# A change to a kernel

A Trainium2 kernel in Tile. Each change is traced through the code before it is run; then its result is given, and at the end why.

## The inputs

From the reference program:

~~~python
D_MODEL = 1024
BATCH = 1
SEQ = 256
DEPTH = 2
N_MIXERS = 2
N_A = (DEPTH + 1) // N_MIXERS
N_B = DEPTH // N_MIXERS
S5_WIDTH = D_MODEL
S5_GROUP = 16
S5_GROUPS = S5_WIDTH // S5_GROUP
S5_STATE = 64
S5_CHUNK = 128
S5_DT_MIN = 1e-3
S5_DT_MAX = 1e-1
N_HEADS = 8
HEAD_DIM = D_MODEL // N_HEADS
ATTN_WIDTH = N_HEADS * HEAD_DIM
MOBA_BLOCK = 256
MOBA_TOPK = 3
Q_BLOCK = 128
ROPE_THETA = 500000.0
ROT_DIM = HEAD_DIM // 4
D_FF = 2816
MACARON_WEIGHT = 0.5
EPS = 1e-6
kernel_name = 'hybrid_s5_moba_macaron'
_drawn_inputs = setup_inputs
def setup_inputs(seed: int = 0) -> dict:
    key = jax.random.key(seed)
    ks = jax.random.split(key, 24)
    f32 = jnp.float32
    nrm = lambda k, shape, scale: jax.random.normal(k, shape, f32) * scale
    x = nrm(ks[0], (BATCH, SEQ, D_MODEL), 1.0)
    ffn_norm = 1.0 + nrm(ks[1], (DEPTH, 2, D_MODEL), 0.02)
    ffn_w_gate = nrm(ks[2], (DEPTH, 2, D_MODEL, D_FF), D_MODEL ** -0.5)
    ffn_w_up = nrm(ks[3], (DEPTH, 2, D_MODEL, D_FF), D_MODEL ** -0.5)
    ffn_w_down = nrm(ks[4], (DEPTH, 2, D_FF, D_MODEL), D_FF ** -0.5)
    mix_norm = 1.0 + nrm(ks[5], (DEPTH, D_MODEL), 0.02)
    s5_w_in = nrm(ks[6], (N_A, D_MODEL, S5_WIDTH), D_MODEL ** -0.5)
    s5_a_re = -0.5 + nrm(ks[7], (N_A, S5_GROUPS, S5_STATE), 0.01)
    s5_a_im = math.pi * jnp.arange(S5_STATE, dtype=f32)[None, None, :] + nrm(ks[8], (N_A, S5_GROUPS, S5_STATE), 0.01)
    s5_log_dt = jax.random.uniform(ks[9], (N_A, S5_GROUPS), f32, math.log(S5_DT_MIN), math.log(S5_DT_MAX))
    s5_b_re = nrm(ks[10], (N_A, S5_GROUPS, S5_STATE, S5_GROUP), (2 * S5_GROUP) ** -0.5)
    s5_b_im = nrm(ks[11], (N_A, S5_GROUPS, S5_STATE, S5_GROUP), (2 * S5_GROUP) ** -0.5)
    s5_c_re = nrm(ks[12], (N_A, S5_GROUPS, S5_GROUP, S5_STATE), S5_STATE ** -0.5)
    s5_c_im = nrm(ks[13], (N_A, S5_GROUPS, S5_GROUP, S5_STATE), S5_STATE ** -0.5)
    s5_d = nrm(ks[14], (N_A, S5_WIDTH), 1.0)
    s5_w_glu = nrm(ks[15], (N_A, S5_WIDTH, S5_WIDTH), S5_WIDTH ** -0.5)
    s5_w_out = nrm(ks[16], (N_A, S5_WIDTH, D_MODEL), S5_WIDTH ** -0.5)
    moba_w_qkv = nrm(ks[17], (N_B, D_MODEL, 3 * ATTN_WIDTH), D_MODEL ** -0.5)
    moba_q_norm = 1.0 + nrm(ks[18], (N_B, HEAD_DIM), 0.02)
    moba_k_norm = 1.0 + nrm(ks[19], (N_B, HEAD_DIM), 0.02)
    moba_w_out = nrm(ks[20], (N_B, ATTN_WIDTH, D_MODEL), ATTN_WIDTH ** -0.5)
    return {'x': x, 'ffn_norm': ffn_norm, 'ffn_w_gate': ffn_w_gate, 'ffn_w_up': ffn_w_up,
            'ffn_w_down': ffn_w_down, 'mix_norm': mix_norm, 's5_w_in': s5_w_in,
            's5_a_re': s5_a_re, 's5_a_im': s5_a_im, 's5_log_dt': s5_log_dt,
            's5_b_re': s5_b_re, 's5_b_im': s5_b_im, 's5_c_re': s5_c_re, 's5_c_im': s5_c_im,
            's5_d': s5_d, 's5_w_glu': s5_w_glu, 's5_w_out': s5_w_out,
            'moba_w_qkv': moba_w_qkv, 'moba_q_norm': moba_q_norm, 'moba_k_norm': moba_k_norm,
            'moba_w_out': moba_w_out}
def setup_inputs(seed=0):
    import zlib
    import numpy as np
    out = dict(_drawn_inputs(seed))
    spreads = {}
    factors = {'ffn_norm': 3.451,
     'mix_norm': 5.563,
     's5_a_re': 8.0,
     's5_b_re': 2.82,
     's5_b_im': 2.855,
     's5_c_re': 2.825,
     's5_c_im': 2.855,
     'moba_q_norm': 8.0,
     'moba_k_norm': 8.0}
    for name, (base, spread) in spreads.items():
        noise = np.random.default_rng([zlib.crc32(name.encode()), seed]).standard_normal(out[name].shape)
        drawn = base * np.exp(spread * noise) if base else spread * noise
        out[name] = __import__('jax').numpy.asarray(drawn.astype(out[name].dtype))
    for name, factor in factors.items():
        out[name] = (out[name] * factor).astype(out[name].dtype)
    return out
~~~

## The kernel

This version passes the check below. Parts that the changes do not touch are left out, as marked.

~~~python
import math
from contextlib import ExitStack
import numpy as np
import concourse.bass as bass
import concourse.tile as tile
from concourse import mybir
from concourse._compat import with_exitstack
F32 = mybir.dt.float32
F32R = mybir.dt.float32r
AF = mybir.ActivationFunctionType
OP = mybir.AluOpType
AX = mybir.AxisListType
# ... lines 13 to 27 left out
class Stream:
# ... lines 29 to 84 left out
    def pump(self, n=1):
        while n > 0 and self.can() and self.old(self.halves[self.ns][0]):
            self.split()
            n -= 1
    def get(self, u, i):
        s = self.first[u] + i
        while self.ns <= s:
            assert self.can(), (s, self.ns, self.nd)
            self.split()
        return self.hl[s][:2]
    def release(self, u, i):
        s = self.first[u] + i
        self.slots.append(self.hl.pop(s)[2])
@with_exitstack
def trunk_kernel(ctx: ExitStack, tc, x, ffn_norm, ffn_w_gate, ffn_w_up, ffn_w_down, mix_norm,
# ... lines 100 to 108 left out
    sp = ctx.enter_context(tc.tile_pool(name="small", bufs=2))
    fp = ctx.enter_context(tc.tile_pool(name="ffn", bufs=2))
    pp = ctx.enter_context(tc.tile_pool(name="ps", bufs=1, space=bass.MemoryType.PSUM))
    dp = ctx.enter_context(tc.tile_pool(name="scratch", bufs=1, space=bass.MemoryType.DRAM))
    def psM():
        return pp.tile([128, 512], F32, name="pM", tag="M", bufs=2)
    def psR():
        return pp.tile([128, 512], F32, name="pR", tag="R", bufs=2)
    def psA(i):
        return pp.tile([128, 512], F32, name=f"pA{i}", tag=f"A{i}", bufs=1)
    mm = nc.tensor.matmul
    NB = 8
# ... lines 121 to 125 left out
    where = {}
    GAIN = {"f00": None, "f01": 8, "f10": 16, "f11": 24, "s5": 32, "moba": 40}
    def add(key, load, gains=None):
        where[key] = len(units)
# ... lines 130 to 132 left out
        def f(t):
            v = t.rearrange("p (k c) -> p k c", c=512)
            cs = slice(j * 256, (j + 1) * 256)
            for k in range(0, 4, step):
                if ahead:
                    ahead.pop(0)()
                r = slice(a * 512 + k * 128, a * 512 + (k + step) * 128)
                for o, w in ((0, ffn_w_gate), (256, ffn_w_up)):
                    nc.sync.dma_start(v[:, k:k + step, o:o + 256],
                                      w[l, i, r, cs].rearrange("(k p) c -> p k c", p=128))
        return f
    def ld_rows(w, r0):
        def f(t):
            nc.sync.dma_start(t.rearrange("p (k c) -> p k c", c=1024),
                              w[r0:r0 + 256, :].rearrange("(k p) c -> p k c", p=128))
        return f
    def ld_cols(w, r0, c0):
        def f(t):
            nc.sync.dma_start(t.rearrange("p (k c) -> p k c", c=512),
                              w[r0:r0 + 512, c0:c0 + 512].rearrange("(k p) c -> p k c", p=128))
# ... lines 153 to 162 left out
        for nh in range(2):
# ... lines 164 to 190 left out
    ident = cst[:, 0:128]
# ... lines 192 to 224 left out
    st = Stream(nc, units, rp, hp)
    gT = cp.tile([128, 48], F32, name="gT")
    st.gT = gT
    def gains():
        ps = psR()
        nc.tensor.transpose(ps[:, 0:32], gn, ident[0:32, 0:32])
# ... lines 231 to 234 left out
    def more_gains():
        ps = psR()
        nc.tensor.transpose(ps[:, 0:16], gm2, ident[0:16, 0:16])
        nc.vector.tensor_copy(gT[:, 32:48], ps[:, 0:16])
    X = {}
    XP = [xp]
    Rr = {}
    def rsq(o, v, n):
# ... lines 243 to 246 left out
        nc.gpsimd.tensor_scalar(e, e, -0.5, 1.5, op0=OP.mult, op1=OP.add)
# ... lines 248 to 255 left out
    def prep(t, n, ph, sq=True):
        if (ph, "x") not in X:
            X.clear()
            X[ph, "x"] = True
            X["h"], X["l"] = home(XP[0], ph)
        hh = h[t][:, n * 512:(n + 1) * 512]
        ps = psR()
        pv = ps.rearrange("p (k c) -> p k c", c=128)
        for k in range(4):
            nc.tensor.transpose(pv[:, k, :], hh[:, k * 128:(k + 1) * 128], ident)
        xh, xl = (X[p][:, n * 4:n * 4 + 4, t * 128:t * 128 + 128] for p in "hl")
        nc.scalar.activation(xh, pv, AF.Copy)
        nc.vector.tensor_tensor(xl, pv, xh.bitcast(F32), op=OP.subtract)
        if sq:
            squares(t, n)
    def squares(t, n):
# ... lines 272 to 276 left out
        if n == 1:
            v = sp.tile([128, 1], F32, name="ms", tag="ms", bufs=4)
            nc.gpsimd.tensor_tensor(v, SS[t][:, 0:1], SS[t][:, 1:2], op=OP.add)
            nc.gpsimd.tensor_scalar(v, v, 1.0 / D, EPS, op0=OP.mult, op1=OP.add)
            r = sp.tile([128, 1], F32, name="rr", tag="rr", bufs=4)
            rsq(r, v, 1)
            Rr[t] = r
    RP = [None]
    def diag_of_r():
        for t in range(2):
            Rr["diag", t] = RP[0].tile([128, 128], F32, name="rdiag", tag="rdiag", bufs=2)
            nc.vector.tensor_scalar(Rr["diag", t], ident, Rr[t], None, op0=OP.mult)
    def rows_of_r():
        ps = psR()
        for t in range(2):
            mm(ps[:, t * 128:(t + 1) * 128], ones, Rr["diag", t], start=True, stop=True)
        Rr["row"] = RP[0].tile([128, 256], F32, name="rrow", tag="rrow", bufs=1)
        nc.vector.tensor_copy(Rr["row"], ps[:, 0:256])
    def finish(t, n, acc, scale):
        hh = h[t][:, n * 512:(n + 1) * 512]
        nc.vector.scalar_tensor_tensor(hh, acc, scale, hh, op0=OP.mult, op1=OP.add)
    def boundary(nxt, parts, acc, scale, mid=None, pumps=()):
        if nxt is not None and nxt[0] == "f":
            order = [(0, 0), (1, 0), (0, 1), (1, 1)]
        else:
            order = [(0, 0), (0, 1), (1, 0), (1, 1)]
        for i in range(2):
            for part in parts[:-1]:
                part(*order[i])
            if mid is not None and i == 0:
                mid()
        for i, (t, n) in enumerate(order):
            for part in parts[-1:] if i < 2 else parts:
                part(t, n)
            finish(t, n, acc[2 * t + n], scale)
            if nxt is None:
                store(t, n)
            elif i:
                prep(*order[i - 1], nxt)
            if i in pumps:
                st.pump()
    def entry_hooks(ph):
        return {2: [lambda: prep(1, 1, ph)]}
    def mm3(o, xh, xl, wh, wl, start, stop):
        mm(o, xh, wh, start=start, stop=False)
        mm(o, xh, wl, start=False, stop=False)
        mm(o, xl, wh, start=False, stop=stop)
    def product(o, t, uA, uB, hooks, pumps=(1, 5)):
        for k in range(8):
            for f in hooks.get(k, ()):
                f()
            u = (uA, uB)[k // 4]
            wh, wl = st.get(u, (k % 4) // 2)
            c = slice((k % 2) * 512, (k % 2) * 512 + 512)
            ts = slice(t * 128, t * 128 + 128)
            mm3(o, X["h"][:, k, ts], X["l"][:, k, ts], wh[:, c], wl[:, c], k == 0, k == 7)
            if k % 2:
                if k in pumps:
                    st.pump()
                if t == 1:
                    st.release(u, (k % 4) // 2)
    def bank_mm(acc, t, n, lh, ll, u, kks, first, last, tail=1):
        for kk in kks:
            wh, wl = st.get(u, kk)
            c = slice(n * 512, n * 512 + 512)
            xh, xl = (a[:, kk, t * 128:t * 128 + 128] for a in (lh, ll))
            o, stop = acc[2 * t + n], last and kk == kks[-1]
            mm(o, xh, wh[:, c], start=first and kk == kks[0], stop=False)
            mm(o, xh, wl[:, c], start=False, stop=False)
            w = 512 // tail
            for a in range(0, 512, w):
                mm(o[:, a:a + w], xl, wh[:, n * 512 + a:n * 512 + a + w], start=False, stop=stop)
# ... lines 349 to 354 left out
    def ffn(tag, nxt, hooks, fill, to_rows, to_columns):
        V = nc.vector
        acc = [None] * 4
        AT, AC = {}, {}
        def gu(j, t, hooks):
            us = [where[tag, "g", j, a] for a in range(2)]
            ps = psM()
            ts = slice(t * 128, t * 128 + 128)
            for k in range(8):
                for fn in hooks.get(k, ()):
                    fn()
                fill(0.7)
                wh, wl = st.get(us[k // 4], (k % 4) // 2)
                c = slice((k % 2) * 512, (k % 2) * 512 + 512)
                mm3(ps, X["h"][:, k, ts], X["l"][:, k, ts], wh[:, c], wl[:, c], k == 0, k == 7)
                if k % 2:
                    if k < 7 and (j, t, k) != (L, 1, 5):
                        st.pump()
                    if t == 1:
                        st.release(us[k // 4], (k % 4) // 2)
            gated(j, t, ps)
        def gu0():
            us = [where[tag, "g", 0, a] for a in range(2)]
            pt = [psA(2 * t) for t in range(2)]
            for q in range(4):
                u = us[q // 2]
                for t in range(2):
                    for f in hooks.get((q, t), ()):
                        f()
                    ts = slice(t * 128, t * 128 + 128)
                    fill(1.4)
                    wh, wl = st.get(u, q % 2)
                    for i, (part, w) in enumerate((("h", wh), ("l", wh), ("h", wl))):
                        for k in range(2):
                            mm(pt[t], X[part][:, 2 * q + k, ts], w[:, k * 512:k * 512 + 512],
                               start=q + i + k == 0, stop=q + i + k == 6)
                st.release(u, q % 2)
            return pt
        def gated(j, t, ps, pumps=1):
            sg = fp.tile([128, 512], F32, name="sg", tag="gr", bufs=2)[:, 0:256]
            nc.scalar.activation(sg, ps[:, 0:256], AF.Silu, scale=Rr[t])
            if (j, t) != (L, 1):
                st.pump(pumps)
            AC[t] = fp.tile([128, 256], F32, name="act", bufs=2)
            V.scalar_tensor_tensor(AC[t], ps[:, 256:512], Rr[t], sg, op0=OP.mult, op1=OP.mult)
        def tr(j, t):
            if t == 0:
                AT[j] = []
                for i, n in enumerate(("ah", "al")):
                    o = AO[2 * i + j % 2]
                    a2 = fp.tile([128, 640], F32R, name=n, bufs=2)
                    AT[j].append(a2[:, o:o + 512].rearrange("p (f c) -> p f c", c=256))
            ps = psR()
            pv = ps[:, 0:256].rearrange("p (f c) -> p f c", c=128)
            a = AC.pop(t)
            for f in range(2):
                nc.tensor.transpose(pv[:, f, :], a[:, f * 128:(f + 1) * 128], ident)
            ah, al = (x[:, :, t * 128:t * 128 + 128] for x in AT[j])
            nc.scalar.activation(ah, pv, AF.Copy)
            V.tensor_tensor(al, pv, ah.bitcast(F32), op=OP.subtract)
        def dn(j, f):
            u = where[tag, "d", j]
            for t in range(2):
                for n in range(2):
                    if j == 0 and f == 0:
                        acc[2 * t + n] = psA(2 * t + n)
                    bank_mm(acc, t, n, *AT[j], u, [f], j == 0 and f == 0, False)
                    fill(0.7)
                if t == 1:
                    st.release(u, f)
                st.pump()
# ... lines 426 to 437 left out
        def part(j, f):
            return lambda t, n: bank_mm(acc, t, n, *AT[j], where[tag, "d", j], [f], False, (j, f) == (L, 1))
        boundary(nxt, [part(L - 1, 1), part(L, 0), part(L, 1)], acc, 0.5, lambda: tr(L, 1))
        st.release(where[tag, "d", L - 1], 1)
        for i in range(2):
            st.release(where[tag, "d", L], i)
    def ffn_w(tag, nxt, entry):
        V = nc.vector
        acc = [None] * 4
        AT = {}
        def gu(j, f, hooks):
            us = [where[tag, "g", j, a] for a in range(2)]
            ps = psM()
            for k in range(8):
                for fn in hooks.get(k, ()):
                    fn()
                wh, wl = st.get(us[k // 4], (k % 4) // 2)
                xh, xl = X["h"][:, k, :], X["l"][:, k, :]
                for i in range(2):
                    c = (k % 2) * 512 + i * 256 + f * 128
                    o = ps[:, i * 256:(i + 1) * 256]
                    a, b = wh[:, c:c + 128], wl[:, c:c + 128]
                    mm(o, a, xh, start=k == 0 and i == 0, stop=False, skip_group_check=True)
                    mm(o, a, xl, start=False, stop=False, skip_group_check=True)
                    mm(o, b, xh, start=False, stop=k == 7, skip_group_check=True)
                if k % 2:
                    if k < 7 and (j, f, k) not in ((0, 0, 1), (L, 1, 5)):
                        st.pump()
                    if f == 1:
                        st.release(us[k // 4], (k % 4) // 2)
            return ps
        def act(j, f, ps):
            gr = fp.tile([128, 2, 256], F32, name="gr", bufs=2)
            V.tensor_tensor(gr, ps.rearrange("p (i c) -> p i c", i=2),
                            Rr["row"][:, None, :].to_broadcast([128, 2, 256]), op=OP.mult)
            sg = fp.tile([128, 256], F32, name="sg", bufs=1)
            nc.scalar.activation(sg, gr[:, 0, :], AF.Silu)
            if (j, f) != (L, 1):
                st.pump()
            a = fp.tile([128, 256], F32, name="act", bufs=2)
            V.tensor_tensor(a, gr[:, 1, :], sg, op=OP.mult)
            if f == 0:
                AT[j] = []
                for i, n in enumerate(("ah", "al")):
                    o = AO[2 * i + j % 2]
                    a2 = fp.tile([128, 640], F32R, name=n, bufs=2)
                    AT[j].append(a2[:, o:o + 512].rearrange("p (f c) -> p f c", c=256))
            ah, al = (x[:, f, :] for x in AT[j])
            nc.scalar.activation(ah, a, AF.Copy)
            V.tensor_tensor(al, a, ah.bitcast(F32), op=OP.subtract)
        def dn(j, f):
            u = where[tag, "d", j]
            for t in range(2):
                for n in range(2):
                    if j == 0 and f == 0:
                        acc[2 * t + n] = psA(2 * t + n)
                    bank_mm(acc, t, n, *AT[j], u, [f], j == 0 and f == 0, False, 2 if t + n == 2 else 1)
                if t == 1:
                    st.release(u, f)
                st.pump()
        L = NJ - 1
        for j in range(NJ):
            if j == 0:
                hooks = {}
                for k, fn in zip((0, 0, 2, 3, 4), (lambda: None, lambda: None, diag_of_r, lambda: warm(AF.Silu), rows_of_r)):
                    hooks.setdefault(k, []).append(fn)
                p0 = gu(0, 0, entry)
                hooks[4].append(lambda: act(0, 0, p0))
                p1 = gu(0, 1, hooks)
# ... lines 507 to 513 left out
        def part(j, f):
            return lambda t, n: bank_mm(acc, t, n, *AT[j], where[tag, "d", j], [f], False, (j, f) == (L, 1))
        boundary(nxt, [part(L - 1, 1), part(L, 0), part(L, 1)], acc, 0.5)
        st.release(where[tag, "d", L - 1], 1)
        for i in range(2):
            st.release(where[tag, "d", L], i)
    def tables(tp):
        V, P = nc.vector, nc.gpsimd
# ... lines 522 to 525 left out
        def ts(o, a, s1, s2, op0, op1, eng=V):
# ... lines 527 to 531 left out
        TT = T("tt", 2, 4, 4, 2, 16)
# ... lines 533 to 555 left out
        ps = psR()
        nc.tensor.transpose(ps[:, 0:32], scn[:, 0, :], ident[0:32, 0:32])
        nc.tensor.transpose(ps[:, 32:64], scn[:, 1, :], ident[0:32, 0:32])
        nc.tensor.transpose(ps[:, 64:96], dtb.rearrange("q g p -> q (g p)"), ident[0:32, 0:32])
# ... lines 560 to 562 left out
        i2 = ident[0:32, 0:32].rearrange("p (g n) -> p g n", g=2)
        V.reduce_sum(gm, i2, axis=AX.X)
        i16 = tp.tile([32, 16], F32, name="i16")
        P.tensor_tensor(i16, i2[:, 0], i2[:, 1], op=OP.add)
# ... lines 567 to 572 left out
        nc.scalar.activation(rho, are, AF.Exp, scale=4.0)
        yield
        ps = psR()
        nc.tensor.transpose(ps[0:32, 0:32], dnat, ident[0:32, 0:32])
# ... lines 577 to 586 left out
        def e_init(hf):
            qs = slice(16 * hf, 16 * hf + 16)
# ... lines 589 to 592 left out
        def e_step(m, q0=0, nq=16, part=None):
# ... lines 594 to 600 left out
            if part != 0:
                tt(o[:, 0], u[:, 0], v[:, 1], OP.subtract)
                tt(o[:, 1], u[:, 1], v[:, 0], OP.add)
# ... lines 604 to 610 left out
        pt(den, e0, e1, OP.add)
        pt(aim, ai, dt, OP.mult)
        pts(q, aim, 1.0 / TWO_PI, OP.mult, MAGIC, OP.add)
        pts(q, q, MAGIC, OP.subtract)
# ... lines 615 to 617 left out
        for k, c in enumerate((c1, c2, c3)):
            pts(e0, q, c, OP.mult)
            pt(y, y if k else aim, e0, OP.subtract)
        pts(y, y, 0.5, OP.mult)
        pt(y2, y, y, OP.mult)
        for k, n in enumerate(range(15, 1, -2)):
            if k:
                pt(sc, sc, cf7[:, k, :, None].to_broadcast([128, 2, 32]), OP.add)
# ... lines 626 to 628 left out
        pts(sc, sc, 1.0, OP.add)
        pt(sn, sn, y, OP.mult)
        rden = T("rden", 32)
        def dbl(s_o, c_o, s_i, c_i):
# ... lines 633 to 635 left out
            pts(c_o, e1, -2.0, OP.mult, 1.0, OP.add)
# ... lines 637 to 646 left out
        def cm(o, x, y):
            pt(u2, lt[:, :, :, x], lt[:, None, 0, :, y].to_broadcast([128, 2, 32]), OP.mult)
            pt(w2, lt[:, :, :, x], lt[:, None, 1, :, y].to_broadcast([128, 2, 32]), OP.mult)
            pt(lt[:, 0, :, o], u2[:, 0], w2[:, 1], OP.subtract)
            pt(lt[:, 1, :, o], u2[:, 1], w2[:, 0], OP.add)
# ... lines 652 to 655 left out
        pts(y, lr, -1.0, OP.add)
        pt(e0, y, ar, OP.mult)
        pt(e1, li, ai, OP.mult)
        pt(e0, e0, e1, OP.add)
# ... lines 660 to 662 left out
        pt(e0, e0, e1, OP.subtract)
# ... lines 664 to 683 left out
        def b_all(k):
# ... lines 685 to 688 left out
            else:
                u, v = (z.rearrange("p (i b x) -> p i b x", b=8, i=2) for z in (z0, z1))
                o = cb.rearrange("p b m i q n -> p b m i (q n)")[:, :, 1]
                tt(o[:, :, 0], u[:, 0], v[:, 1], OP.subtract)
                tt(o[:, :, 1], u[:, 1], v[:, 0], OP.subtract)
        def c_tr(i, a):
            ps = psR()
            for b in range(4):
                nc.tensor.transpose(ps[0:64, b * 128:(b + 1) * 128], cn[:, i, 4 * a + b, :], ident)
            pv = ps[0:64].rearrange("p (b q g n) -> p b q g n", b=4, g=2, n=16)
            for g in range(2):
                nc.scalar.activation(cb[g * 64:(g + 1) * 64, 4 * a:4 * a + 4, 0, i], pv[:, :, :, g, :], AF.Copy)
        HALF = [slice(0, 64), slice(64, 128)]
# ... lines 702 to 706 left out
        def sums(b, i):
# ... lines 708 to 713 left out
            tt(ZC[b][:, :, i, :, 16:80], x, y, (OP.subtract, OP.add)[i])
        def spread(b):
            d_diag(b)
            tv, mv = (o.rearrange("p i q s g n -> p (i q) s g n") for o in (TT, MPs[b % 2]))
            zv = ZC[b].rearrange("p m i q (s n) -> p m (i q) s n", n=16)
            for g, r in enumerate(HALF):
                nc.scalar.activation(tv[r, :, :, g, :], zv[r, 0, :, 1:5], AF.Copy)
                nc.scalar.activation(mv[r, :, :, g, :], zv[r, 1, :, 1:5], AF.Copy)
# ... lines 722 to 724 left out
        def t1_tab(b, i):
            t1 = tp.tile([128, 4, 128], F32, name="t1", tag="n0", bufs=2)
            ps = psR()
            for q4 in range(4):
                nc.tensor.transpose(ps[:, q4 * 128:(q4 + 1) * 128],
                                    MPs[b % 2][:, i, q4].rearrange("p s g n -> p (s g n)"), ident)
            nc.scalar.activation(t1.rearrange("p q c -> p (q c)"), ps, AF.Copy)
            nc.gpsimd.dma_start(dA[b][:, i * 512:(i + 1) * 512], t1.rearrange("p q c -> p (q c)"))
# ... lines 733 to 737 left out
        def t3_tab(b):
            t3 = t3s[b % 2]
            ps = psR()
            zc = ZC.pop(b)
            pk = ps[0:32, 0:256].rearrange("p (q t c) -> p q t c", q=4, c=16)
            for qq in range(4):
                for i in range(2):
                    mm(ps[0:32, qq * 64:(qq + 1) * 64], MPs[b % 2][:, i, qq, 3].rearrange("p g n -> p (g n)"),
                       zc[:, 0, i, qq, 0:64], start=qq == 0 and i == 0, stop=False, skip_group_check=True)
            mm(pk[:, :, 0, :], ident[0:32, 0:32], DG.pop(b), start=False, stop=True, skip_group_check=True)
            tv = t3.rearrange("p q t (g c) -> p q t g c", c=16)
            for s in range(4):
                for g in range(2):
                    nc.scalar.activation(tv[32 * s:32 * s + 32, :, s:4, g, :], pk[:, :, 0:4 - s, :], AF.Identity,
                                         scale=gm[:, g:g + 1])
            nc.gpsimd.dma_start(dB[b][:, 1024:1536], t3.rearrange("p q t c -> p (q t c)"))
        work = []
        def add_e(hf, b=None):
            at = E_AT
            for i, (c, f) in enumerate(((0.6, (e_init, hf)), (0.5, (e_step, 1)), (0.6, (e_step, 2)), (0.8, (e_step, 4)),
                         (1.4, (e_step, 8)), (1.3, (e_step, 16, 0, 16, 0)), (0.9, (e_step, 16, 0, 16, 1)),
                         (1.3, (e_step, 32, 0, 8, 0)), (0.9, (e_step, 32, 0, 8, 1)),
                         (1.3, (e_step, 32, 8, 8, 0)), (0.9, (e_step, 32, 8, 8, 1)), (0.0, (e_store, hf)))):
                if b is not None and i == 3:
                    add_spread(b)
                work.append((c, at, f, (), -4))
        def add_spread(b):
            work.append((0.0, B_AT, (spread, b), [(t3_tab, b), (t1_tab, b, 0), (t1_tab, b, 1)], 3 * (b - 1)))
        add_e(0)
        for k, w in enumerate((1.2, 1.2, 1.4)):
            work.append((w, B_AT, (b_all, k), (), -4))
        for b in range(NB):
            for w, f in ((1.2, (muls, b, 0)), (None, b - 1), (1.2, (muls, b, 1)), (0.7, (sums, b, 0)), (0.7, (sums, b, 1))):
                if w is not None:
                    work.append((w, B_AT, f, (), 0))
                elif b:
                    add_spread(b - 1)
        add_e(1, NB - 1)
        later = [(C_AT + 1.4 * k, c_tr) + divmod(k, 2) for k in range(4)]
        done = [-4]
        dma = list(zip(LOADS, loads))
        credit, then = 0.0, slot[0]
        while work or later or dma:
            now = slot[0]
            credit, then = min(credit + DENSE * (now - then), 1.5), now
            while dma and dma[0][0] <= now:
                dma.pop(0)[1]()
            if later and later[0][0] <= now:
                f = later.pop(0)
                f[1](*f[2:])
                done[0] += 1
            while work and work[0][1] <= now and credit >= work[0][0] and done[0] >= work[0][4]:
                w, _, f, pe, _ = work.pop(0)
                f[0](*f[1:])
                credit -= w
                t = max([now + LAG] + [a[0] + PACE for a in later])
                later += [(t + PACE * k,) + a for k, a in enumerate(pe)]
# ... lines 795 to 808 stand in the diff
        nc.sync.dma_start(TE[b], dE[b // 4].rearrange("p (i q c) -> p i q c", i=2, c=65)[:, :, (b % 4) * 4:(b % 4) * 4 + 4])
    def ld_b(b):
        TB[b] = LP[0].tile([128, 1536], F32, name="TB", bufs=3)
        nc.sync.dma_start(TB[b], dB[b])
    def s5(nxt, entry):
        V, P = nc.vector, nc.gpsimd
# ... lines 815 to 845 stand in the diff
            pv = [wp.tile([128, 2, 4, 64], F32, name=f"pv{i}", bufs=1) for i in range(2)]
            zi = wp.tile([128, 2, 4, 65], F32, name="zi", bufs=1)
            zo = wp.tile([128, 2, 4, 65], F32, name="zo", bufs=2)
            hr = wp.tile([128, 2, 4, 64], F32, name="hr", bufs=2)
            def bc(a, lo):
                return a[:, :, :, lo:lo + 64].to_broadcast([128, 2, 4, 64])
# ... lines 852 to 859 stand in the diff
                                     zi[:, i].rearrange("p q c -> p (q c)"), 0.0, op0=OP.mult, op1=OP.add)
            z = zo[:, :, :, 0:64]
            P.tensor_tensor(pv[0], z, bc(ec, 0), op=OP.mult)
            P.tensor_tensor(pv[1], z, bc(es, 0), op=OP.mult)
# ... lines 864 to 876 stand in the diff
                ld_e(b + 2)
        def y_out(b):
            tb = TB.pop(b)
            v2 = tb[:, 0:1024].rearrange("p (i q c) -> p i q c", i=2, c=128)
# ... lines 881 to 913 stand in the diff
            wh, wl = st.get(u, b % 2)
            for o in os:
                d = acc[o // 2][:, (o % 2) * 256:(o % 2) * 256 + 256]
                c = slice(o * 128, o * 128 + 128)
                mm(d, wh[:, c], gh, start=b == 0 and o % 2 == 0, stop=False, skip_group_check=True)
                mm(d, wh[:, c], gl, start=False, stop=False, skip_group_check=True)
# ... lines 920 to 926 stand in the diff
            nc.scalar.activation(sg, acc[i].rearrange("p (a c) -> p a c", a=2), AF.Sigmoid)
            g = gf[i]
            V.tensor_tensor(g, g, sg, op=OP.mult)
            gh, gl = (GT[p][:, 2 * i:2 * i + 2, :] for p in "hl")
            V.tensor_copy(gh, g)
            V.tensor_tensor(gl, g, gh.bitcast(F32), op=OP.subtract)
        def so(b, t, n, last=False):
            u = where["so", b]
            if b == 0:
# ... lines 936 to 967 stand in the diff
            gate(i)
        for b in range(2):
            for t in range(2):
                for n in range(2):
                    so(b, t, n)
                if t == 1:
                    for i in range(2):
                        st.release(where["so", b], i)
                st.pump(2 - b * t)
        boundary(nxt, [lambda t, n: so(2, t, n), lambda t, n: so(3, t, n, True)], acc, 1.0, pumps=(1, 2))
        for b in (2, 3):
            for i in range(2):
                st.release(where["so", b], i)
        XP[0] = xp
    def moba(nxt):
        V, P = nc.vector, nc.gpsimd
        SCL = 128 ** -0.5
        with tc.tile_pool(name="moba", bufs=1) as wp:
            gq = wp.tile([128, 2, 128], F32, name="gq")
            for i, g in enumerate((moba_q_norm, moba_k_norm)):
                nc.sync.dma_start(gq[:, i, :], bass.AP(tensor=g.tensor, offset=g.offset,
                                                       ap=[[0, 128], [1, 128]]))
            vs = [wp.tile([128, D], F32, name=f"vs{t}") for t in range(2)]
            oa = wp.tile([128, 4224], F32R, name="oa")
            oh, ol = (oa[:, OO + 2048 * i:OO + 2048 * i + 2048].rearrange("p (k c) -> p k c", c=256)
                      for i in range(2))
            qkT, QS, QN, SC, PR, PT = {}, {}, {}, {}, {}, {}
            def chunk(kind, hh, t, hooks):
                uA, uB = where[kind, hh, 0], where[kind, hh, 1]
                ps = psM()
                product(ps, t, uA, uB, hooks)
                if kind == "v":
                    nc.scalar.activation(vs[t][:, hh * 512:(hh + 1) * 512], ps, AF.Identity, scale=Rr[t])
                    return
                qs = fp.tile([128, 512], F32, name="qs", tag="gr", bufs=2)
                nc.scalar.activation(qs, ps, AF.Identity, scale=Rr[t])
                ss = wp.tile([128, 4], F32, name="qss", bufs=2)
                sq = wp.tile([128, 128], F32, name="qsq", bufs=1)
                for i in range(4):
                    nc.scalar.activation(sq, qs[:, i * 128:(i + 1) * 128], AF.Square, accum_out=ss[:, i:i + 1])
                P.tensor_scalar(ss, ss, 1.0 / 128, EPS, op0=OP.mult, op1=OP.add)
                rs = wp.tile([128, 4], F32, name="qrs", bufs=2)
                rsq(rs, ss, 4)
                QS[kind, hh, t] = (qs, rs)
            def rope(kind, hh, t):
                qs, rs = QS.pop((kind, hh, t))
                qn = wp.tile([128, 4, 128], F32, name="qn", bufs=2)
# ... lines 1015 to 1021 left out
                m = [wp.tile([128, 4, 16], F32, name=f"rp{i}", bufs=1) for i in range(4)]
# ... lines 1023 to 1026 left out
                V.tensor_tensor(x1, m[0], m[1], op=OP.subtract)
                V.tensor_tensor(x2, m[2], m[3], op=OP.add)
                QN[kind, hh, t] = qn
            def qk_tr(kind, hh, t):
                if t == 0:
                    qkT[kind, hh] = wp.tile([128, 4, 256], F32, name=kind + "T", bufs=2)
                qn = QN.pop((kind, hh, t))
                ps = psR()
                pv = ps.rearrange("p (i c) -> p i c", c=128)
                for i in range(4):
                    nc.tensor.transpose(pv[:, i, :], qn[:, i, :], ident)
                nc.scalar.activation(qkT[kind, hh][:, :, t * 128:(t + 1) * 128], pv, AF.Copy)
            def scores(hd):
                hh, i = divmod(hd, 4)
                q, k = qkT["q", hh], qkT["k", hh]
                ps = psA(i)
                mm(ps[:, 0:128], q[:, i, 0:128], k[:, i, 0:128], start=True, stop=True)
                mm(ps[:, 128:384], q[:, i, 128:256], k[:, i, 0:256], start=True, stop=True)
                dv = ps.rearrange("p (a c) -> p a c", c=256)[:, :, 0:128]
                V.tensor_tensor(dv, dv, cmask[:, None, :].to_broadcast([128, 2, 128]), op=OP.add)
                mx = wp.tile([128, 2], F32, name="mx", bufs=3)
                V.reduce_max(mx[:, 0:1], ps[:, 0:128], axis=AX.X)
                V.reduce_max(mx[:, 1:2], ps[:, 128:384], axis=AX.X)
                V.tensor_scalar(mx, mx, -SCL, None, op0=OP.mult)
                SC[hd] = (ps, mx)
            def expo(hd):
                ps, mx = SC.pop(hd)
                pr = wp.tile([128, 384], F32, name="pr", bufs=4)
                sm = wp.tile([128, 2], F32, name="sm", bufs=4)
                nc.scalar.activation(pr[:, 0:128], ps[:, 0:128], AF.Exp, bias=mx[:, 0:1], scale=SCL,
                                     accum_out=sm[:, 0:1])
                nc.scalar.activation(pr[:, 128:384], ps[:, 128:384], AF.Exp, bias=mx[:, 1:2], scale=SCL,
# ... lines 1059 to 1065 left out
            def p_tr(hd):
                pr, _ = PR.pop(hd)
                ps = psR()
                for i in range(3):
                    nc.tensor.transpose(ps[:, i * 128:(i + 1) * 128], pr[:, i * 128:(i + 1) * 128], ident)
                PT[hd] = wp.tile([128, 384], F32, name="pT", bufs=7)
                nc.scalar.activation(PT[hd], ps[:, 0:384], AF.Copy)
            def p_v(hd):
                p = PT.pop(hd)
                ps = psR()
                c = slice(hd * 128, hd * 128 + 128)
                mm(ps[:, 0:256], vs[0][:, c], p[:, 0:256], start=True, stop=False)
                mm(ps[:, 128:256], vs[1][:, c], p[:, 256:384], start=False, stop=True)
                nc.scalar.activation(oh[:, hd, :], ps[:, 0:256], AF.Copy)
                V.tensor_tensor(ol[:, hd, :], ps[:, 0:256], oh[:, hd, :].bitcast(F32), op=OP.subtract)
            plan = {}
            def at(slot, fn, *a):
                plan.setdefault(divmod(slot, 4), []).append(lambda: fn(*a))
# ... lines 1084 to 1093 left out
            for i, (kind, hh, t) in enumerate(prods):
                hooks = {2 * s + 1: plan.get((i, s), []) for s in range(4)}
                if i == 0:
                    hooks.update(entry_hooks("moba"))
                chunk(kind, hh, t, hooks)
            acc = [None] * 4
            def mo(b, t, n, last=False):
                u = where["mo", b]
                if b == 0:
                    acc[2 * t + n] = psA(2 * t + n)
                bank_mm(acc, t, n, oh[:, 2 * b:2 * b + 2, :], ol[:, 2 * b:2 * b + 2, :], u, [0, 1], b == 0, last)
            for b in range(2):
                for t in range(2):
                    for n in range(2):
                        mo(b, t, n)
                    if t == 1:
                        for i in range(2):
                            st.release(where["mo", b], i)
                    for fn in plan.get((12, 2 * b + t), []):
# ... lines 1113 to 1115 left out
                    st.pump(2)
            boundary(nxt, [lambda t, n: mo(2, t, n), lambda t, n: mo(3, t, n, True)], acc, 1.0)
            for b in (2, 3):
                for i in range(2):
                    st.release(where["mo", b], i)
    pre = []
    tab = tables(tabp) if "s5" in phases else iter(())
# ... lines 1123 to 1127 left out
    st.clock = clock
    for u in range(RAW):
        st.issued[u] = -100.0
    def fill(dt):
# ... lines 1132 to 1134 left out
        while extra and slot[0] > extra[0][0]:
            extra.pop(0)[1]()
    def quarter(q, mid=lambda: None):
        if not X:
            X[phases[0], "x"] = True
            X["h"], X["l"] = home(XP[0], phases[0])
        pv = [psA(1 + 2 * k)[:, 0:256] for k in range(2)]
        for k in range(2):
            for t in range(2):
                c = (2 * q + k) * 128
                nc.tensor.transpose(pv[k][:, t * 128:(t + 1) * 128].rearrange("p (s i) -> p i s", s=4),
                                    xn[t][:, c:c + 128], ident)
            if k == 0:
                mid()
        for k in range(2):
            g = gT[:, 2 * q + k:2 * q + k + 1]
            xh, xl = (X[p][:, 2 * q + k, :] for p in "hl")
            nc.scalar.activation(xh, pv[k], AF.Identity, scale=g)
            nc.vector.scalar_tensor_tensor(xl, pv[k], g, xh.bitcast(F32), op0=OP.mult, op1=OP.subtract)
    def busy(n):
        ps = psR()
        for _ in range(n):
            mm(ps[:, 0:128], ones, ones, start=True, stop=True)
    ss4 = sp.tile([128, 2, 2], F32, name="ss4", tag="ss4", bufs=1)
    v2, rn, r2 = (sp.tile([128, 2], F32, name=n, tag=n, bufs=1) for n in ("ms2", "rn2", "rr2"))
# ... lines 1160 to 1163 left out
    def factors():
        nc.gpsimd.tensor_tensor(v2, ss4[:, :, 0], ss4[:, :, 1], op=OP.add)
        nc.gpsimd.tensor_scalar(v2, v2, 1.0 / D, EPS, op0=OP.mult, op1=OP.add)
        rsq(rn, v2, 2)
        st.slots.append(HB - 1)
    def to_rows():
        ps = psR()
        nc.tensor.transpose(ps[0:2, 0:128], rn, ident)
        rT.append(sp.tile([128, 256], F32, name="rT", tag="sq", bufs=1)[0:2, 0:128])
        nc.vector.tensor_copy(rT[0].rearrange("p (s i) -> p s i", s=4), ps[0:2, 0:128].rearrange("p (i s) -> p s i", s=4))
    def to_columns():
        ps = psR()
        nc.tensor.transpose(ps[:, 0:2], rT[0], ident[0:2, 0:2])
        nc.vector.tensor_copy(r2, ps[:, 0:2])
        for t in range(2):
            Rr[t] = r2[:, t:t + 1]
# ... lines 1180 to 1182 left out
    ps = psR()
    for a in ("h",) * 4 + ("l",) * 7:
        mm(ps[:, 0:256], X[a][:, 1, 0:128], X["h"][:, 1, :], start=True, stop=True)
    st.pump()
    next(tab, None)
    square(0, 0)
    first = {(0, 1): [st.pump, lambda: next(tab, None), lambda: quarter(1), lambda: square(1, 0)],
             (1, 0): [lambda: next(tab, None), lambda: quarter(2), st.pump, lambda: square(0, 1)],
             (1, 1): pre,
             (2, 0): [lambda: quarter(3), st.pump, lambda: square(1, 1), factors],
             (3, 0): [st.pump], (3, 1): [st.pump, lambda: warm(AF.Silu)]}
    for i, ph in enumerate(phases):
        nxt = phases[i + 1] if i + 1 < len(phases) else None
        if ph[0] == "f":
            if i:
                with tc.tile_pool(name="rows", bufs=1) as RP[0]:
                    ffn_w(ph, nxt, entry_hooks(ph))
            else:
                ffn(ph, nxt, first, fill, to_rows, to_columns)
            if i and phases[i - 1] == "s5":
                xstack.close()
        else:
            if ph == "s5":
# ... lines 1206 to 1208 left out
                s5(nxt, i > 0)
            else:
                moba(nxt)
def host_consts():
# ... lines 1213 to 1216 left out
    c[:, 128:256] = np.where(pos[None, :] <= pos[:, None], 0.0, NEG).astype(np.float32)
# ... lines 1218 to 1246 left out
~~~

## The check

Each version is built for the chip and then run in the instruction-level simulator with its race detector on. The run must end, and the outputs must be finite and agree with the reference within bounds. A version can fail by a data race, a semaphore race, a deadlock, NaN or inf, wrong values, a read of memory that it has not written, or a refusal by the build. The simulator fills memory that was never written with NaN and refuses most reads of bytes that still belong to an earlier tile. Tile gives a tile its slot at its first write; tiles of one tag take their slots in the order in which the code first writes them, while other ready work may be reordered; a deadlock over slots is found when the kernel is built.

## Change 1, to the kernel above

~~~diff
--- before.py
+++ after.py
@@ -795,14 +795,15 @@
             yield
         tstack.close()
         LP.append(lstack.enter_context(tc.tile_pool(name="load", bufs=3)))
-        for b in range(3):
+        for b in range(4):
             ld_a(b)
-            ld_e(b)
+            if b < 3:
+                ld_e(b)
         for b in range(3):
             ld_b(b)
     LP, TA, TE, TB = [], {}, {}, {}
     def ld_a(b):
-        TA[b] = LP[0].tile([128, 1024], F32, name="TA", bufs=3)
+        TA[b] = LP[0].tile([128, 1024], F32, name="TA", bufs=4)
         nc.sync.dma_start(TA[b], dA[b])
     def ld_e(b):
         TE[b] = LP[0].tile([128, 2, 4, 65], F32, name="TE", bufs=3)
@@ -815,31 +816,59 @@
         wstack = ExitStack()
         wp = wstack.enter_context(tc.tile_pool(name="s5", bufs=1))
         S, H = {}, {}
-        GT, GS = {}, {}
+        GT, YG = {}, {}
         acc = [None] * 4
         U = wp.tile([128, 32, 2, 32], F32, name="U")
         gf = [fp.tile([128, 640], F32, name="gf", tag=("ah", "al")[i // 2], bufs=2)[:, 0:512]
               .rearrange("p (f c) -> p f c", c=256) for i in range(4)]
-        def w_in(nh, t, hooks, pumps=(1, 5)):
-            uA, uB = where["win", nh, 0], where["win", nh, 1]
+        def w_in(c0, w, t, hooks, pumps=(1, 5)):
+            nh, cc = divmod(c0, 512)
+            us = [where["win", nh, a] for a in range(2)]
             ps = psM()
-            product(ps, t, uA, uB, hooks, pumps)
-            us = wp.tile([128, 512], F32, name="us", bufs=1)
-            nc.scalar.activation(us, ps, AF.Identity, scale=Rr[t])
-            V.transpose(U[:, nh * 16:(nh + 1) * 16, t, :], us.rearrange("p (q c) -> p q c", c=32))
-        def t1(b):
-            tv = TA.pop(b).rearrange("p (i q c) -> p i q c", i=2, c=128)
-            ps = psA(b) if b < 4 else psM()
+            ts = slice(t * 128, t * 128 + 128)
+            for k in range(8):
+                for f in hooks.get(k, ()):
+                    f()
+                wh, wl = st.get(us[k // 4], (k % 4) // 2)
+                c = slice((k % 2) * 512 + cc, (k % 2) * 512 + cc + w)
+                mm3(ps[:, 0:w], X["h"][:, k, ts], X["l"][:, k, ts], wh[:, c], wl[:, c], k == 0, k == 7)
+                if k % 2:
+                    if t == 1 and cc + w == 512:
+                        st.release(us[k // 4], (k % 4) // 2)
+                    if k in pumps:
+                        st.pump()
+            un = wp.tile([128, 512], F32, name="un", bufs=1)[:, 0:w]
+            nc.scalar.activation(un, ps[:, 0:w], AF.Identity, scale=Rr[t])
+            V.transpose(U[:, c0 // 32:(c0 + w) // 32, t, :], un.rearrange("p (q c) -> p q c", c=32))
+        def t1h(b0, half):
+            bs = (b0, b0 + 1)
+            if half == 0:
+                for b in bs:
+                    S[b] = psA(b) if b < 4 else psM()
+            tv = [TA[b].rearrange("p (i q c) -> p i q c", i=2, c=128) for b in bs]
             for i in range(2):
                 for q in range(4):
                     c = i * 256 + q * 64
-                    mm(ps[:, c:c + 64], tv[:, i, q, :], U[:, 4 * b + q, :, :], start=True, stop=True)
-            S[b] = ps
+                    for j in range(4):
+                        x, g = (j + half) % 2, (j + j // 2) % 2
+                        r = half ^ x
+                        mm(S[bs[x]][g * 64:g * 64 + 64, c:c + 64], tv[x][r * 64:r * 64 + 64, i, q, g * 64:g * 64 + 64],
+                           U[r * 64:r * 64 + 64, 4 * bs[x] + q, :, :], start=half + i + q == 0, stop=half == 1,
+                           skip_group_check=True)
+            if half == 0:
+                order = wp.tile([64, 8], F32, name="order", bufs=2)
+                nc.scalar.activation(order, S[bs[1]][0:64].rearrange("p (x c) -> p x c", c=64)[:, :, 0], AF.Copy)
+            else:
+                for b in bs:
+                    del TA[b]
+                for b in bs:
+                    if b + 4 < NB:
+                        ld_a(b + 4)
         def rot(b):
             sv = S.pop(b).rearrange("p (i q c) -> p i q c", i=2, c=64)
             e = TE.pop(b)
             ec, es = (e[:, None, i] for i in range(2))
-            rh = wp.tile([128, 4, 65], F32, name="rh", bufs=2)
+            rh = wp.tile([128, 4, 65], F32, name="rh", bufs=1)
             V.memset(rh[:, :, 0:1], 0.0)
             nc.scalar.activation(rh[:, :, 1:65], rho[:, 4 * b:4 * b + 4, None].to_broadcast([128, 4, 64]), AF.Copy)
             wv = [fp.tile([128, 2, 4, 64], F32, name=f"wv{i}", tag="gr", bufs=2) for i in range(2)]
@@ -852,8 +881,8 @@
             V.memset(zi[:, :, :, 0:1], 0.0)
             V.tensor_tensor(wv[0], sv, bc(ec, 1), op=OP.mult)
             V.tensor_tensor(wv[1], sv, bc(es, 1), op=OP.mult)
-            V.tensor_tensor(zi[:, 0, :, 1:65], wv[0][:, 0], wv[1][:, 1], op=OP.subtract)
-            V.tensor_tensor(zi[:, 1, :, 1:65], wv[0][:, 1], wv[1][:, 0], op=OP.add)
+            V.scalar_tensor_tensor(zi[:, 0, :, 1:65], wv[0][:, 0], 1.0, wv[1][:, 1], op0=OP.mult, op1=OP.subtract)
+            V.scalar_tensor_tensor(zi[:, 1, :, 1:65], wv[0][:, 1], 1.0, wv[1][:, 0], op0=OP.mult, op1=OP.add)
             for i in range(2):
                 V.tensor_tensor_scan(zo[:, i].rearrange("p q c -> p (q c)"),
                                      rh.rearrange("p q c -> p (q c)"),
@@ -864,13 +893,6 @@
             P.tensor_tensor(hr[:, 0], pv[0][:, 0], pv[1][:, 1], op=OP.add)
             P.tensor_tensor(hr[:, 1], pv[0][:, 1], pv[1][:, 0], op=OP.subtract)
             H[b] = hr
-        def t1ld(b):
-            t1(b)
-            if b + 3 < NB:
-                ld_a(b + 3)
-        def t1rot(b):
-            t1ld(b)
-            rot_ld(b)
         def rot_ld(b):
             rot(b)
             if 0 < b < NB - 2:
@@ -881,33 +903,30 @@
             v3 = tb[:, 1024:1536].rearrange("p (q c) -> p q c", c=128)
             ps = psR()
             hr = H.pop(b)
-            for q in range(4):
-                o = ps[:, q * 64:(q + 1) * 64]
-                mm(o, v3[:, q, :], U[:, 4 * b + q, :, :], start=True, stop=False)
-                mm(o, v2[:, 0, q, :], hr[:, 0, q, :], start=False, stop=False)
-                mm(o, v2[:, 1, q, :], hr[:, 1, q, :], start=False, stop=True)
+            for t in range(2):
+                for x in range(3):
+                    for q in range(4):
+                        u, v = ((U[:, 4 * b + q, t, :], v3[:, q, :]) if x == 0 else
+                                (hr[:, x - 1, q, t * 32:t * 32 + 32], v2[:, x - 1, q, :]))
+                        mm(ps[q * 32:q * 32 + 32, t * 128:t * 128 + 128], u, v, start=x == 0, stop=x == 2,
+                           skip_group_check=True)
             if b + 3 < NB:
                 ld_b(b + 3)
-            yg = wp.tile([128, 4, 2, 32], F32, name="yg", bufs=1)
-            nc.scalar.activation(yg.rearrange("p q t c -> p (q t c)"), ps[:, 0:256], AF.Gelu_apprx_tanh)
-            gs = wp.tile([128, 2, 4, 32], F32, name="gs", bufs=2)
-            for t in range(2):
-                V.transpose(gs[:, t], yg[:, :, t, :])
-            GS[b] = gs
-        def g_tr(b):
-            ps = psR()
-            gs = GS.pop(b)
+            yg = fp.tile([128, 256], F32, name="yg", tag="act", bufs=2)
+            nc.scalar.activation(yg, ps[:, 0:256], AF.Gelu_apprx_tanh)
+            YG[b] = yg
+        def g_parts(b):
+            yg = YG.pop(b)
             if b == 0:
                 GT["h"], GT["l"] = home(xp, "g")
-            for t in range(2):
-                nc.tensor.transpose(ps[:, t * 128:(t + 1) * 128], gs[:, t].rearrange("p q c -> p (q c)"),
-                                    ident)
-            nc.scalar.activation(GT["h"][:, b, :], ps[:, 0:256], AF.Copy)
-            V.tensor_tensor(GT["l"][:, b, :], ps[:, 0:256], GT["h"][:, b, :].bitcast(F32), op=OP.subtract)
-            nc.scalar.activation(gf[b // 2][:, b % 2, :], ps[:, 0:256], AF.Copy)
+            g = gf[b // 2][:, b % 2, :]
+            V.transpose(g, yg)
+            nc.scalar.activation(GT["h"][:, b, :], g, AF.Copy)
+            V.scalar_tensor_tensor(GT["l"][:, b, :], g, 1.0, GT["h"][:, b, :].bitcast(F32),
+                                   op0=OP.mult, op1=OP.subtract)
         def glu(b, os=range(8)):
             u = where["glu", b // 2]
-            if b == 0:
+            if (b, os[0]) == (0, 0):
                 for i in range(4):
                     acc[i] = psA(i)
             gh, gl = GT["h"][:, b, :], GT["l"][:, b, :]
@@ -920,7 +939,7 @@
                 mm(d, wl[:, c], gh, start=False, stop=b == NB - 1, skip_group_check=True)
                 if o == 7:
                     st.release(u, b % 2)
-                if o == 3 and b < 5 or o == 7 and b in (3, 4) or o == 5 and b == 4:
+                if (b, o) in GP:
                     st.pump()
         def gate(i):
             sg = fp.tile([128, 2, 256], F32, name="sg", tag="gr", bufs=2)
@@ -936,32 +955,49 @@
                 acc[2 * t + n] = psA(2 * t + n)
             gh, gl = (GT[p][:, 2 * b:2 * b + 2, :] for p in "hl")
             bank_mm(acc, t, n, gh, gl, u, [0, 1], b == 0, last)
-        w_in(0, 0, entry_hooks("s5") if entry else {})
-        w_in(0, 1, {})
-        w_in(1, 0, {3: [lambda: t1rot(0)], 5: [lambda: t1rot(1)]})
-        w_in(1, 1, {1: [lambda: t1rot(2)], 4: [lambda: t1ld(3)]}, ())
+        GP = {(b, o) for b in range(6) for o in (3,)}
+        w_in(0, 256, 0, entry_hooks("s5") if entry else {}, ())
+        w_in(0, 256, 1, {}, ())
+        w_in(256, 256, 0, {5: [lambda: t1h(0, 0)], 7: [lambda: t1h(0, 1)]}, ())
+        w_in(256, 256, 1, {1: [lambda: rot_ld(0)]}, (5,))
+        w_in(512, 512, 0, {4: [lambda: t1h(2, 0)], 5: [lambda: t1h(2, 1), lambda: rot_ld(1)]}, (3, 7))
+        w_in(512, 512, 1, {1: [lambda: rot_ld(2)], 4: [lambda: y_out(0)], 6: [lambda: g_parts(0)]}, (3,))
         rot_ld(3)
-        y_out(0)
         y_out(1)
-        t1ld(4)
-        g_tr(0)
+        g_parts(1)
+        glu(0, range(2))
+        t1h(4, 0)
+        glu(0, range(2, 8))
+        t1h(4, 1)
         rot_ld(4)
         y_out(2)
-        g_tr(1)
-        t1rot(5)
-        for b in range(3, NB):
-            y_out(b)
-            glu(b - 3)
-            if b + 3 < NB:
-                t1rot(b + 3)
-            g_tr(b - 1)
+        g_parts(2)
+        glu(1)
+        rot_ld(5)
+        y_out(3)
+        g_parts(3)
+        glu(2, range(4))
+        t1h(6, 0)
+        glu(2, range(4, 8))
+        t1h(6, 1)
+        rot_ld(6)
+        y_out(4)
+        g_parts(4)
+        glu(3)
+        rot_ld(7)
+        y_out(5)
+        g_parts(5)
+        glu(4)
+        y_out(6)
+        g_parts(6)
+        glu(5)
+        y_out(7)
+        g_parts(7)
         wstack.close()
         lstack.close()
         XP[0] = xstack.enter_context(tc.tile_pool(name="xt2", bufs=1))
-        g_tr(7)
         st.pump(2)
         warm(AF.Sigmoid)
-        glu(5)
         for i in range(4):
             glu(6, (2 * i, 2 * i + 1))
             glu(7, (2 * i, 2 * i + 1))
~~~

### Trace

1. Hunks in order.
- Preamble: `ld_a` for b=0..3, `ld_e` for 0..2; tag TA goes to `bufs=4` (+4 KiB per partition).
- `w_in` takes column ranges, releases units only at `t == 1 and cc + w == 512`, and evacuates through `un`.
- `t1` becomes `t1h`: 64×64 matmuls into `S[b0]`, `S[b0+1]` (A0..A3 or tag M), a ScalarE read `order`, then `ld_a(b + 4)`.
- `rh` goes to `bufs=1`; the two `zi` ops become `scalar_tensor_tensor` with scalar 1.0.
- `t1ld` and `t1rot` are removed.
- `y_out` swaps operands, writes `ps[q*32:q*32+32, t*128:...]` in tag R; `yg` moves to `fp` tag "act".
- `g_tr` becomes `g_parts`: a VectorE transpose into `gf`, no PSUM.
- `glu` allocates `acc` at `(0,0)` and pumps by `GP`.
- The schedule is rewritten.

2. `w_in`. Calls (0,256), (256,256), (512,512) give (nh,cc) = (0,0), (0,256), (1,0). The U slices are 0:8, 8:16, 16:32. Releases happen at the fourth call (256+256=512) and the sixth (0+512). Does `t1h` read U before it is written? `t1h(0,·)` needs q 0..7, both t, written by calls one and two. `t1h(2,·)` in call five needs 8..15, finished in call four. `y_out(0)` reads 0..3. `t1h(4)` follows call six. Every read comes after its writer.

3. `t1h` coverage, as (x,g,r):
- half 0: j0 (0,0,0), j1 (1,1,1), j2 (0,1,0), j3 (1,0,1).
- half 1: j0 (1,0,0), j1 (0,1,1), j2 (1,1,0), j3 (0,0,1).
Each (x,g) gets r=0 and r=1 once, so the 128-deep contraction is complete. Operand starts are 0 or 64, and `lhsT` and `rhs` share `r*64`, as the tile position requires.

4. Written-bits. `start=half + i + q == 0` holds for four matmuls, one per (x,g): distinct bank × quadrant pairs. The Trainium skill, page "PSUM — Partial Sum Buffer", states that a first matmul clears the bits of the whole bank on the quadrants it writes, and that later ones overwrite where clear and add where set. Columns c=64..448 in half 0 find clear bits and overwrite; half 1 adds. Values match the old single matmul, provided the writes do not collide.

5. Row tiles inside one half. In half 0 bank x=0 only gets r=0 and bank x=1 only r=1; half 1 swaps. No bank sees two row tiles within a half.

6. Row tiles across halves. The same page states that different row tiles may not access one bank at once and that software must synchronise them; Tile gives two TensorE instructions queue order only. The added `order` copy reads `S[bs[1]][0:64]` at columns 0,64,...,448. It waits for half-0 writes there, the last being j3 at i=1,q=3, the final matmul of half 0. Half 1's j0 writes `S[bs[1]][0:64, 0:64]`, so it waits for the ScalarE read. Every half-1 matmul follows j0 in order on TensorE, so all start after half 0 completed. The chain closes the hazard, and column values read are written ones.

7. Earlier writers of those banks. A0..A3 and M slots are reused through tile release, which depends on all accessors of the previous tile. The old M readers are ScalarE or VectorE, so a semaphore lies before the first 64-row write.

8. Tag M, `bufs=2`. `t1h(4,0)` takes both slots after call six, whose `ps` tiles are read by `un`. `t1h(6,0)` needs S4 and S5 released by `rot_ld(4)` and `rot_ld(5)`, both earlier in the code. `glu` uses A tags only. `glu(0, range(2))` writes A0, after `rot_ld(0)`; `glu(0, range(2,8))` writes A1..A3 after `rot_ld(3)`. `glu(0, range(2,8))` has `os[0]=2` and does not reallocate. No cycle forms.

9. TA: four preloads fill four slots. `t1h(0,1)` frees 0,1 and loads 4,5; `t1h(2,1)` loads 6,7; `t1h(4,1)` loads none. TE: 0..2 preloaded, `rot_ld(1)` loads 3 up to `rot_ld(5)` loading 7, as before. For its slot, `ld_a(4)` waits only on `t1h(0,·)`.

10. `hr`, `bufs=2`. Order: rot0, rot1, rot2, y_out0, rot3, y_out1. The third `hr` needs `y_out(0)`, which stands later in code but depends on U, TB[0], hr0 and an R slot. The old schedule ran rot0..rot3 before `y_out(0)`, a deeper case. `y_out(0)` runs on TensorE and ScalarE, while the waiting write is on GpSimd, so the scheduler can place it first. `rh` with one slot: its last reader is the scan of the same `rot`, which precedes the next `rot`.

11. Tags in `fp`. "act" has two slots of [128,256] fp32, the same shape as `yg`; each `yg` is consumed at once by `g_parts`. `gf` tiles: tag "ah" holds gf0, gf1, tag "al" gf2, gf3, first written in order.

12. `y_out` flags. For t=0, x=0: four starts on quadrants 0..3, independent; x=1,2 add. For t=1, x=0 clears bits of the finished t=0 group, but its data remains. All matmuls are full 128-row with 32-column tiles at `q*32`, disjoint partitions, which column tiles may share. q=3 puts the output at partition 96. The Trainium skill, page "TensorE: Matmul & The Clock Gate", allows positions 0/32/64/96 and measures a 4×4 packing.

13. Layout. Old: ps[m, (q,n)] with n=(t,c); the VectorE 32×32 transpose gave gs[(a,c), t, q, i] for m=(a,i); the TensorE transpose gave out[(q,i), (t,a,c)]. New: ps[(q,c), (t,m)] = y[q, m, (t,c)]. The block transpose of block (t,a) in quadrant q gives g[(q,i), (t,a,c)]. The two layouts are equal. `hr[..., t*32:t*32+32]` matches U's (t,c) order. Gelu reads 0:256 on all 128 partitions, all written.

14. `g_parts`. `g` is a contiguous [128,256] fp32 view; the high/low split repeats the old arithmetic with source in SBUF, both inputs at partition 0. `home(xp, "g")` is now called in the hook at k=6 of call six, while `X["h"]`, `X["l"]` are still read at k=6,7. If GT shares X's slot, its write waits for those matmuls, which depend on nothing from `g_parts(0)` except through ScalarE or VectorE queue order of weight splitting. `home` is left out, so slot count is not settled here.

15. Stream. Pumps change and the nh=0 units are held through four calls; `get` asserts `self.can()`. `can` and the slot count are left out. Pumps are empty while the units are held, which points toward no shortage.

16. Space. TA +4 KiB, `order` small; removed `yg` 1 KiB, `gs` 2 KiB, one `rh` about 1 KiB. Net growth is near zero, though in a different pool; the total cannot be formed.

17. Weighing. No certain fault appears. The riskiest new access is half 1's 64-row write into banks written by the other row tile, closed by `nc.scalar.activation(order, S[bs[1]][0:64]...)` for pairs ordered through j0. Residual risks are a bank conflict report for `S[bs[0]]`, a build refusal on space or stream slots, and the unseen `home`. The forecast is a pass.

Verdict before the run: it passes the check (chance of passing: 66 in 100).

### Result

The version passed the check. It also gave the right result on a Trainium2 chip.

## Why change 1 passed

A near version read memory that it had not written, or went out of bounds:

~~~text
RuntimeError: Attempt to read data for psum tensor pA0_2976 (id: 113) accessed memory that's potentially conflicting with
  - pA0_2930 (line 118, id: 110)
~~~

From that version to this one:

~~~diff
--- before.py
+++ after.py
@@ -927,5 +927,5 @@
         def glu(b, os=range(8)):
             u = where["glu", b // 2]
-            if b == 0:
+            if (b, os[0]) == (0, 0):
                 for i in range(4):
                     acc[i] = psA(i)
~~~

The change splits `glu(0)` into `glu(0, range(2))` and `glu(0, range(2, 8))`, so the test `b == 0` is now true twice. The line `if (b, os[0]) == (0, 0):` makes only the first call allocate the four `acc` tiles.

In the near version the second call ran `acc[i] = psA(i)` again. For o = 0, 1 the first call had written `acc[0]`, columns 0:256 and 256:512, into one pA0 tile. The second call covers o = 2..7, that is `acc[1]` to `acc[3]`, so the new `acc[0]` never received the b = 0 product or its `start=b == 0 and o % 2 == 0` matmul. Tag A0 has `bufs=1`, so both tiles share one bank.

The message names a read of `pA0_2976` over bytes of `pA0_2930`. These are likely the second and the first `acc[0]`; the access is likely `glu(1)`'s `start=False` matmul adding onto the earlier tile's bytes. The rule, that bytes still belonging to an earlier tile may not be read, comes from the check and the message. The Trainium skill, page "PSUM — Partial Sum Buffer", says the written-bits belong to the physical bank, so the chip might have added correctly; no chip result for that version is given.

The trace in hindsight. Step 8 decided it: "`glu(0, range(2,8))` has `os[0]=2` and does not reallocate", which is the line the near version lacked.

One sentence of step 15 is false: "Pumps are empty while the units are held". Only the first three `w_in` calls pass `()`; the fourth, `w_in(256, 256, 1, {1: [lambda: rot_ld(0)]}, (5,))`, pumps at k = 5, while the last half of the nh=0 units is still held until the release at k = 7. 

Step 10 argued from "a deeper case" in the old code and from a guess at scheduling for the third `hr` tile. Steps 14 (`home`), 15 (`can`, slot count) and 16 (space total) rested on left-out lines. The build and the run settle those four doubts. The bank conflict on `S[bs[0]]` raised in step 17 was not reported, and the chip gave the right result; whether the `order` copy is needed is not run.

To carry over. When one call of a helper is split into several calls over sub-ranges, check every first-call condition inside it, such as `if b == 0:` around a tile allocation: it must hold once for each tile, or a new PSUM tile is accumulated into without its first matmul.
